# A change to a kernel

A Trainium2 kernel in raw Bass. Each change is traced through the code before it is run; then its result is given, and at the end why.

## The inputs

From the reference program:

~~~python
D_MODEL = 1024
BATCH = 1
SEQ = 256
DEPTH = 2
DEC_BATCH = 8
DEC_SEQ = 1
PAST_LEN = 256
PAGE_SIZE = 128
N_A_LAYERS = DEPTH // 2
N_B_LAYERS = DEPTH - N_A_LAYERS
N_DENSE = (DEPTH + 1) // 2
N_MOE = DEPTH // 2
GLA_HEADS = 4
GLA_KEY_DIM = D_MODEL // 2
GLA_VAL_DIM = D_MODEL
GLA_DK = GLA_KEY_DIM // GLA_HEADS
GLA_DV = GLA_VAL_DIM // GLA_HEADS
GLA_GATE_RANK = 16
GLA_GATE_NORM = 16.0
GLA_CHUNK = 64
GLA_IN_DIM = 2 * GLA_KEY_DIM + 2 * GLA_VAL_DIM + GLA_GATE_RANK
SB_HEADS = 16
SB_HEAD_DIM = D_MODEL // SB_HEADS
SB_QBLOCK = 128
SB_BIAS_INIT = -7.0
D_FF = 2816
N_EXPERTS = 8
TOP_K = 2
D_FF_EXPERT = 3584
EPS = 1e-6
kernel_name = "yoco_gla_stickbreaking_adaln_decoder_step"
~~~

The reference program's inputs, by name, type and shape:

~~~text
x_prompt: float32 [1, 256, 1024]
x_sample: float32 [8, 1, 1024]
cache_k: float32 [20, 128, 16, 64]
cache_v: float32 [20, 128, 16, 64]
state_gla: float32 [1, 8, 4, 128, 256]
page_table: int32 [8, 2]
c_prompt: float32 [1, 1024]
c_sample: float32 [8, 1024]
ada_w: float32 [2, 1024, 6144]
ada_b: float32 [2, 6144]
norm_mix: float32 [2, 1024]
norm_ffn: float32 [2, 1024]
gla_w_in: float32 [1, 1024, 3088]
gla_w_gate2: float32 [1, 16, 512]
gla_b_gate: float32 [1, 512]
gla_norm: float32 [1, 256]
gla_w_out: float32 [1, 1024, 1024]
kv_norm: float32 [1024]
kv_ada_w: float32 [1024, 2048]
kv_ada_b: float32 [2048]
kv_w: float32 [1024, 2048]
sb_w_q: float32 [1, 1024, 1024]
sb_b: float32 [1, 16]
sb_w_out: float32 [1, 1024, 1024]
ffn_w_gate_up: float32 [1, 1024, 5632]
ffn_w_down: float32 [1, 2816, 1024]
moe_w_router: float32 [1, 1024, 8]
moe_b_router: float32 [1, 8]
moe_w_gate_up: float32 [1, 8, 1024, 7168]
moe_w_down: float32 [1, 8, 3584, 1024]
final_norm: float32 [1024]
final_ada_w: float32 [1024, 2048]
final_ada_b: float32 [2048]
~~~

## The kernel

This version passes the check below. Parts that the changes do not touch are left out, as marked.

~~~python
from contextlib import ExitStack
import concourse.bass as bass
from concourse import mybir
ALU = mybir.AluOpType
ACT = mybir.ActivationFunctionType
AX = mybir.AxisListType
F32 = mybir.dt.float32
F32R = mybir.dt.float32r
U32 = mybir.dt.uint32
I32 = mybir.dt.int32
P = 128
D = 1024
# ... lines 13 to 19 left out
STRIP = 32
STRIPS = P // STRIP
# ... lines 22 to 27 left out
FF, FE, NE = 2816, 3584, 8
# ... lines 29 to 39 left out
CAP = 96
ROUNDS = 3
OUT = D // (ROUNDS + 1)
# ... lines 43 to 87 left out
UP_TILES = 4 * HALF_TILES
DOWN_CHUNKS = (4, 4, 4, 4, 3, 3, 3, 3)
PER_E = UP_TILES + len(DOWN_CHUNKS)
# ... lines 91 to 115 left out
def build(nc, A, O, cap=CAP):
    y_prompt, y_sample, k_prompt, v_prompt, gla_prompt, k_sample, v_sample, gla_sample = O
    ctx = ExitStack()
    with ctx:
        def sb(name, shape, dt=F32):
            return ctx.enter_context(nc.sbuf_tensor(name, shape, dt))
        def sem(name):
            return ctx.enter_context(nc.semaphore(name))
# ... lines 124 to 149 left out
        before = sb("before", [P, P])
# ... lines 151 to 157 left out
        c_pad = sb("c_pad", [P, KC, STRIP])
        ada_row = sb("ada_row", [P, 2, 512])
        psum = ctx.enter_context(nc.psum_tensor("psum", [P, 8 * 512], F32))
        pb = [psum[:, i * 512:(i + 1) * 512] for i in range(8)]
        stages = ctx.enter_context(ExitStack())
        def st_sb(stage, name, shape, dt=F32):
            return stage.enter_context(nc.sbuf_tensor(name, shape, dt))
# ... lines 165 to 184 left out
        q_pad, _ = piece(0, [P, GH, NB * STRIP])
# ... lines 186 to 232 left out
        zs, at = piece(at, [P, PAGES, NB, STRIP], work3)
# ... lines 234 to 270 left out
        place = st_sb(over_h_tok, "place", [P, ROUNDS, T])
# ... lines 272 to 286 left out
        row_bc = st_sb(gathered, "row_bc", [P, 3, D])
# ... lines 288 to 293 left out
        silu_e = st_sb(gathered, "silu_e", [P, ROUNDS * 512])
        act_e = st_sb(gathered, "act_e", [P, ROUNDS * 512])
        y_e = st_sb(gathered, "y_e", [P, D])
        y_g = st_sb(gathered, "y_g", [P, D])
# ... lines 298 to 301 left out
        last_kept = y_g[0:KC, 0:3 * P]
# ... lines 303 to 311 left out
        def sel(b):
            return ident[0:NB, b:b + 1].to_broadcast([NB, P])
        S = {}
# ... lines 315 to 317 left out
        named("consts", "c_zero", "small_loaded", "c_loaded", "x_loaded", "vec_turned", "vec_kept",
# ... lines 319 to 336 left out
              "tile_used", "xe_turned", "xe_act_kept", "xe_dve_kept", "gate_up_kept", "e_silu",
              "y_e_kept",
# ... lines 339 to 341 left out
        for general, sparse in (("gateT_done", "once_turned"),
                             ("gateT_kept", "once_kept"),
                             ("gbc_done", "last_gains"),
                             ("gbc_kept", "y_kept_free"),
                             ("gate_half_done", "y_g_kept"),
# ... lines 347 to 349 left out
                             ("gated_ready", "back_turned"),
# ... lines 351 to 403 left out
        def expert_landed(eng, it, j):
            eng.wait_ge(e_loaded[j % E_RING], it * (PER_E // E_RING * 16) + (E_LAND0[j % E_RING] + 16 * (j // E_RING + 1)))
# ... lines 406 to 420 left out
        def _(eng):
# ... lines 422 to 465 left out
            def load(j, it):
                expert, i = it + j // PER_E, j % PER_E
# ... lines 468 to 473 left out
                else:
                    n = DOWN_CHUNKS[i - UP_TILES]
                    lo = sum(DOWN_CHUNKS[:i - UP_TILES]) * P
                    width = OUT
# ... lines 478 to 487 left out
            with eng.Fori(0, NE - 1) as it:
                for j in range(E_RING, PER_E + E_RING):
                    to, src = load(j, it)
                    value = eng.snap(it * PER_E + (j - E_RING + 1))
                    eng.wait_ge(S["tile_used"], value)
                    eng.dma_start(to, src).then_inc(e_loaded[j % E_RING], 16)
            for j in range(E_RING, PER_E):
                to, src = load(j, NE - 1)
                eng.wait_ge(S["tile_used"], (NE - 1) * PER_E + (j - E_RING + 1))
                eng.dma_start(to, src).then_inc(e_loaded[j % E_RING], 16)
        @block.gpsimd
        def _(eng):
# ... lines 500 to 522 left out
            for g in range(STRIPS):
                lo = g * STRIP
                eng.tensor_copy(of_sample[lo:lo + STRIP, :], ident[lo:lo + STRIP, lo + STRIP - NB:lo + STRIP]).then_inc(S["consts"], 1)
# ... lines 526 to 562 left out
            for g in range(STRIPS):
                lo, at0 = g * STRIP, g % 2 * 2 + g // 2
                eng.wait_ge(S["att_consts"], 4 + 2 * g)
                eng.tensor_copy(own[lo:lo + STRIP, :],
                                ident[lo:lo + STRIP, lo + g % 2 * 8:lo + g % 2 * 8 + 8]).then_inc(S["att_consts"], 1)
                eng.wait_ge(S["att_consts"], 5 + 2 * g)
                eng.memset(sel_own[lo:lo + STRIP, at0:at0 + 1], 1.0).then_inc(S["att_consts"], 1)
# ... lines 570 to 600 left out
            def send_outputs(to, of):
                to = to[:, :]
                strip = of[CAP:P, 0:ROUNDS * OUT].rearrange("p (r c) -> p r c", r=ROUNDS)
                eng.dma_start(to[:, 0:ROUNDS * OUT], of[0:CAP, 0:ROUNDS * OUT]).then_inc(S["y_e_sent"], 16)
                eng.dma_start(to[:, ROUNDS * OUT:D].rearrange("(r p) c -> p r c", p=STRIP), strip).then_inc(S["y_e_sent"], 16)
# ... lines 606 to 610 left out
            with eng.If(busiest <= cap):
                eng.wait_ge(S["last_sent"], 16)
                for n in range(3):
                    eng.dma_start(row_bc[:, n, :], last_rows[n].partition_broadcast(P)).then_inc(S["last_spread"], 16)
# ... lines 615 to 617 left out
                eng.nop().then_inc(S["y_kept_free"], 1)
                for e in range(NE - 1):
                    eng.wait_ge(S["xe_turned"], 2 * (e + 2))
                    expert_rows(min(e + 2, NE - 1))
                    eng.wait_ge(S["y_e_kept"], e + 1)
                    send_outputs(expert_out[e * CAP:(e + 1) * CAP, :], y_e)
                    eng.wait_ge(S["y_e_sent"], 32 * (e + 1))
                    eng.nop().then_inc(S["y_kept_free"], 1)
# ... lines 626 to 642 left out
        def _(eng):
# ... lines 644 to 666 left out
            def ada_strips(i, half):
                whole = len(ADA_PARTS[PART_OF[i]]) > 1
                for g in range(STRIPS):
                    at = half * STRIPS + g
                    k = 2 * (i - FIRST_OF[i]) + half if whole else at
                    last = eng.matmul(part_bank(i)[g * STRIP:(g + 1) * STRIP, :], c_pad[:, k, :],
# ... lines 673 to 793 left out
            def turn_kv_s():
                eng.wait_ge(S["scores_kept"], 1)
                for g in range(GH):
                    to = pb[7][g * STRIP:(g + 1) * STRIP, :]
                    eng.matmul(to[:, 0:P], big[:, GH + g, T - STRIP:T], ident[:], start=True, stop=True)
                    for a in range(2):
                        last = eng.matmul(to[:, (a + 1) * P:(a + 2) * P], big[:, 8 + 2 * g + a, T - STRIP:T], ident[:], start=True, stop=True)
                last.then_inc(S["kvs_turned"], 1)
            def updates(c):
# ... lines 803 to 808 left out
                half = slice(c % 2 * C, c % 2 * C + C)
# ... lines 810 to 814 left out
            def outputs(t):
                eng.wait_ge(S["state_ready"], 3 + t)
                for g in range(GH):
                    for c in (2 * t, 2 * t + 1):
                        half = slice(c % 2 * C, c % 2 * C + C)
                        last = eng.matmul(pb[4 + 2 * t + g // 2][half, (g % 2) * DV:(g % 2 + 1) * DV], st[half, t * GH + g, :],
                                          vtok[half, t, g * DV:(g + 1) * DV], start=True, stop=c == 0)
                    for c in (2 * t, 2 * t + 1):
                        half = slice(c % 2 * C, c % 2 * C + C)
# ... lines 824 to 827 left out
            def outer(b):
                for g in range(GH):
                    rows_g = slice(g * STRIP, (g + 1) * STRIP)
# ... lines 831 to 843 left out
            def outputs_s(b):
# ... lines 845 to 848 left out
                for g in range(GH):
                    last = eng.matmul(pb[4][g * STRIP:(g + 1) * STRIP, 0:DV], q_pad[:, g, b * STRIP:(b + 1) * STRIP],
# ... lines 851 to 937 left out
            def z_products(g):
# ... lines 939 to 941 left out
                heads = [slice(a * SD, (a + 1) * SD) for a in range(2)]
                for a in range(2):
                    eng.matmul(to[a][:, 0:384], sixty_fourth[:], bias_r[:, 2 * g + a:2 * g + a + 1].to_broadcast([P, 384]),
                               start=True, stop=False, skip_group_check=True)
                for a in range(2):
                    eng.matmul(to[a][:, 0:256].rearrange("p (s t) -> p s t", s=2), ident_r[:],
                               never[:].unsqueeze(1).to_broadcast([P, 2, P]), start=False, stop=False, skip_group_check=True)
# ... lines 949 to 964 left out
            def values(g):
# ... lines 966 to 969 left out
                v = [slice(D + (2 * g + a) * SD, D + (2 * g + a + 1) * SD) for a in range(2)]
# ... lines 971 to 975 left out
            def values_s(i):
# ... lines 977 to 981 left out
                for page in range(PAGES):
                    for g in range(STRIPS):
                        a, odd = g % 2, g // 2
                        lo = (odd * 2 + page) * D + a * 512
                        last = eng.matmul(pb[5][g * STRIP:(g + 1) * STRIP, :], zs[:, page, 2 * i + odd, :], vt[:, lo:lo + 512],
# ... lines 987 to 1084 left out
            with eng.If(busiest <= cap):
# ... lines 1086 to 1096 left out
                def up_rounds(outs, tokens, j, k, width, first, stop):
                    pieces = expert_cols(j, k, 0, 4 * width).rearrange("p (c s i) -> p c s i", c=4, s=4)
                    for r in range(ROUNDS):
                        for s in range(4):
                            last = eng.matmul(outs[r][s * STRIP:(s + 1) * STRIP, :].rearrange("p (c i) -> p c i", c=4),
                                              tokens[:, r * STRIP:(r + 1) * STRIP], pieces[:, :, s, :], start=first, stop=stop,
                                              skip_group_check=True)
                    return last
                def rounds(outs, tokens, j, k, width, first, stop, opens):
                    for r in range(ROUNDS):
                        start = first and r in opens
                        w, rest = expert_cols(j, k, r * width, width), expert_cols(j, k, ROUNDS * width, width)
                        for g in range(ROUNDS):
                            strip = slice(g * STRIP, (g + 1) * STRIP)
                            eng.matmul(outs[r][strip, :], tokens[:, strip], w, start=start, stop=stop, skip_group_check=True)
                        last = eng.matmul(outs[r][CAP:P, :], tokens[:, r * STRIP:(r + 1) * STRIP], rest, start=start, stop=stop,
                                          skip_group_check=True)
                    return last
                down_outs = [psum[:, 6 * 512 + r * OUT:6 * 512 + (r + 1) * OUT] for r in range(ROUNDS)]
# ... lines 1116 to 1121 left out
                        for j in range(4):
                            last = eng.transpose(pb[bank][:, j * P:(j + 1) * P], x[:, 4 * a + j, t * P:(t + 1) * P], ident[:])
                        last.then_inc(S["once_turned"], 1)
                def turn_place():
                    eng.wait_ge(S["rows_placed"], 6)
                    eng.wait_ge(S["once_kept"], 1)
                    for t in range(TT):
                        n = TOK[t]
                        eng.transpose(pb[2][0:CAP, t * P:t * P + n], place_tok[0:n, t, :], ident[0:n, 0:n])
                    for s in range(ROUNDS):
                        for t in range(TT):
                            n = TOK[t]
                            at0 = (s // 2) * T + t * P
                            last = eng.matmul(pb[2 + s % 2][CAP:P, at0:at0 + n] if s < 2 or t < 1 else
                                              pb[3][CAP:P, T + (t - 1) * P:T + (t - 1) * P + n],
                                              place_tok[0:n, t, s * STRIP:(s + 1) * STRIP], ident[0:n, 0:n],
                                              start=True, stop=True, skip_group_check=True)
                    last.then_inc(S["once_turned"], 1)
                def turn_early_s():
                    eng.wait_ge(S["x_final"], 3)
                    for k in range(KC):
                        last = eng.transpose(pb[4][:, k * NB:(k + 1) * NB], back[2][0:NB, 1, k * P:(k + 1) * P], ident[0:NB, 0:NB])
                    last.then_inc(S["back_turned"], 1)
                def last_samples():
                    eng.wait_ge(S["y_e_kept"], NE)
                    for k in range(KC):
                        to = pb[5][:, k * NB:(k + 1) * NB]
                        if k < 2 * ROUNDS:
                            last = eng.matmul(to, y_e[0:CAP, k * P:(k + 1) * P], place[0:CAP, 0, TP:T], start=True, stop=True)
                            continue
                        for s in range(ROUNDS):
                            at0 = s * OUT + (k - 2 * ROUNDS) * P
                            last = eng.matmul(to, y_e[CAP:P, at0:at0 + P], place[CAP:P, s, TP:T], start=s == 0, stop=s == ROUNDS - 1)
                    last.then_inc(S["back_turned"], 1)
                def last_tokens(t):
# ... lines 1157 to 1164 stand in the diff
                    last.then_inc(S["back_turned"], 1)
                turn_x()
                turn_place()
                eng.wait_ge(S["expert_rows"], 16)
                turn_rows(6)
                eng.wait_ge(S["once_kept"], 5)
                eng.wait_ge(S["rows_placed"], 7)
                for e in range(NE):
                    eng.wait_ge(S["xe_act_kept"], e + 1)
                    eng.wait_ge(S["xe_dve_kept"], e + 1)
                    for j in range(PER_E):
                        if j < UP_TILES:
                            half, s, tile = j // (2 * HALF_TILES), j % (2 * HALF_TILES) // HALF_TILES, j % HALF_TILES
                            if tile == 0 and s == 0 and e + half >= 1:
                                eng.wait_ge(S["e_silu"], 2 * e + half)
                            if tile == 0 and s == 1 and e + half >= 1:
                                eng.wait_ge(S["gate_up_kept"], 2 * e + half)
                            if tile == 0 and s == 1 and e + half == 0:
                                eng.wait_ge(S["rows_placed"], 5)
                            expert_landed(eng, e, j)
                            width = HALVES[half][1]
                            outs = [pb[3 * s + r][:, 0:width] for r in range(ROUNDS)]
                            for n in range(2):
                                k = 2 * tile + n
                                last = up_rounds(outs, xe[:, k, :], j, n, width, k == 0, k == KC - 1)
                        else:
                            i = j - UP_TILES
                            if i in (0, 4):
                                eng.wait_ge(S["at_kept"], 2 * e + 1 + i // 4)
                            if i == 0 and e >= 1:
                                eng.wait_ge(S["y_e_kept"], e)
                            expert_landed(eng, e, j)
                            for k in range(DOWN_CHUNKS[i]):
                                c = sum(DOWN_CHUNKS[:i]) + k
                                last = rounds(down_outs, at[:, c, :], j, k, OUT, c == 0, c == FEC - 1, opens=(0, 2))
                        last.then_inc(S["tile_used"], 1)
                        if j == ROWS_TURN_AT and e + 1 < NE:
                            eng.wait_ge(S["expert_rows"], 16 * (e + 2))
# ... lines 1203 to 1213 stand in the diff
                last.then_inc(S["hs_turned"], 1)
            with eng.Else():
                eng.wait_ge(S["expert_rows"], 16)
                eng.wait_ge(S["down_kept"], 1)
                for t in range(TT):
                    n = TOK[t]
                    last = eng.transpose(pb[4][0:NE, t * P:t * P + n], gate_tok[0:n, t, :], ident[0:n, 0:n])
                last.then_inc(S["gateT_done"], 1)
                eng.wait_ge(S["gateT_kept"], 1)
                for e in range(NE):
                    if e >= 2:
                        eng.wait_ge(S["gbc_kept"], e - 1)
                    eng.matmul(pb[6 + e % 2][:, 0:T], sel(e), gateT[:], start=True, stop=True).then_inc(S["gbc_done"], 1)
                def up_columns(j, k, chunk, n):
                    return expert_cols(j, k, chunk // n * n * P, n * P).rearrange("p (c n) -> p n c", n=n)[:, chunk % n, :]
                with eng.Fori(0, NE) as it:
                    for part in range(4):
                        half, s = part // 2, part % 2
                        tiles = range(part * HALF_TILES, (part + 1) * HALF_TILES)
                        for j in tiles:
                            expert_landed(eng, it, j)
# ... lines 1235 to 1268 left out
        def _(eng):
# ... lines 1270 to 1274 left out
            def split(m, late=False):
# ... lines 1276 to 1285 left out
                eng.copy(unit(w_hi, kind, m, ks), quarter(slot(kind, i), kind, m % 4, ks)).then_inc(S["hi_ready"], 1)
# ... lines 1287 to 1293 left out
            eng.copy(c_pad[:, :, 0:NC9], pb[5][:, 0:P].rearrange("p (k c) -> p k c", c=16)[:, :, 0:NC9]).then_inc(S["c_kept"], 1)
            def ada_copy(i):
# ... lines 1296 to 1301 left out
                eng.copy(ada_row[:, part % 2, :], part_bank(i)).then_inc(S["ada_copied"], 1)
# ... lines 1303 to 1319 left out
            def high_part(k):
# ... lines 1321 to 1323 left out
                eng.activation(hh[:, k, 0:TP], x_scaled[:, k, 0:TP], ACT.Identity, bias=mod[:, SHIFT[MIX0] + k, 0:1],
                               scale=gain[:, MIX0, k, 0:1]).then_inc(S["hh_ready"], 1)
# ... lines 1326 to 1331 left out
            eng.copy(hh[:, :, TP:T], h[:, :, TP:T]).then_inc(S["hsh_ready"], 1)
# ... lines 1333 to 1338 left out
            def norm(m, splits=True, during=(), after=None):
# ... lines 1340 to 1352 left out
                if m in SHORT:
                    eng.wait_ge(S["hs_ready"], m + 1)
                    eng.copy(hh[:, :, TP:T], h[:, :, TP:T]).then_inc(S["hsh_ready"], 1)
# ... lines 1356 to 1364 left out
                for k in range(KC + 1):
                    if k < KC:
                        eng.wait_ge(S["scaled"], m * KC + k + 1)
                        eng.activation(h[:, k, 0:TP], h[:, k, 0:TP], ACT.Identity, bias=mod[:, SHIFT[m] + k, 0:1],
                                       scale=gain[:, m, k, 0:1]).then_inc(S["h_ready"], 1)
                    if splits and k >= 1:
# ... lines 1371 to 1373 left out
                        eng.copy(hh[:, k - 1, :], h[:, k - 1, :]).then_inc(S["hh_ready"], 1)
# ... lines 1375 to 1384 left out
            eng.copy(rT, pb[5][0:GR, 0:T]).then_inc(S["r_kept"], 1)
            def log_sigmoid():
# ... lines 1387 to 1393 left out
                link(eng.activation(t_abs, t_abs, ACT.Exp, scale=-1.0))
# ... lines 1395 to 1399 left out
            def keep_v(t):
                eng.wait_ge(S["v_turned"], t + 1)
                eng.copy(vtok[:, t, 0:512], pb[4])
                eng.copy(vtok[:, t, 512:D], pb[5])
                eng.copy(ktok[:, t, :], pb[6]).then_inc(S["v_kept"], 1)
            for i in range(24):
                if i == 4:
                    log_sigmoid()
                if 11 <= i < 19:
                    if i == 11:
                        eng.wait_ge(S["args_ready"], 1)
                    eng.activation(*factors[i - 11], ACT.Exp, scale=1.0 / 16.0).then_inc(S["exps_ready"], 1)
                got = block("gla_in", i)
                if i < 4:
                    ins = eng.activation(big[:, i, :], got, ACT.Copy, scale=float(DK) ** -0.5)
                else:
                    ins = eng.copy(big[:, i, :], got)
# ... lines 1417 to 1419 left out
                if i == 22:
                    eng.wait_ge(S["kvs_turned"], 1)
                    eng.copy(rows_kv, pb[7][:, 0:3 * P]).then_inc(S["kvs_kept"], 1)
            def scale_o(t):
# ... lines 1424 to 1429 left out
                eng.activation(root, root, ACT.Sqrt, bias=tiny[:], scale=1.0 / DV).then_inc(S["o_root"], 1)
                eng.wait_ge(S["o_rstd"], t + 1)
                for g in range(GH):
                    last = eng.activation(o_tok[:, t, g * DV:(g + 1) * DV], got[g], ACT.Copy, scale=ss_o[:, t * GH + g:t * GH + g + 1])
# ... lines 1434 to 1442 left out
            for b in range(NB):
                if b in BESIDE_STATES:
                    ada(4 * BESIDE_STATES[b], 4 * BESIDE_STATES[b] + 4)
                if b in (4, 6):
                    t = b // 6
                    eng.wait_ge(S["o_gated"], 2 * t + 2)
                    eng.copy(by_half(hh, t), by_half(h, t)).then_inc(S["o_hi"], 1)
# ... lines 1450 to 1454 left out
            eng.activation(root, root, ACT.Sqrt, bias=tiny[:], scale=1.0 / DV).then_inc(S["o_root"], 1)
            eng.wait_ge(S["o_rstd"], 3)
            eng.activation(o_s, pb[4][:, 0:DV], ACT.Copy, scale=root).then_inc(S["os_scaled"], 1)
            eng.wait_ge(S["o_gated"], 6)
            eng.copy(hh[:, :, TP:T], h[:, :, TP:T]).then_inc(S["hh_ready"], KC)
# ... lines 1460 to 1465 left out
            for i in range(FFC + 1):
# ... lines 1467 to 1474 left out
                if i >= 1:
                    eng.wait_ge(S["kept_dve"], empt[BLOCK_AT["ffn_up", 2 * i - 2]][1])
                    eng.copy(act_hi[:, i - 1, :], act32[:, (i - 1) % 2, :]).then_inc(S["act_hi_ready"], 1)
# ... lines 1478 to 1480 left out
            for i in range(8):
                eng.activation(kvq[:, 16 + i, :], block("sb_q", i), ACT.Copy, scale=float(SD) ** -0.5).then_inc(S["kept_act"], 1)
            norm(KV)
            eng.wait_ge(S["qs_turned"], 1)
            eng.copy(qs_tok[:, 0:512], pb[4][0:NB, :])
            eng.copy(qs_tok[:, 512:D], pb[5][0:NB, :]).then_inc(S["qs_kept"], 1)
            def keep_kv(i):
                t, q = TURNS[i]
                eng.wait_ge(S["kv_turned"], i + 1)
                eng.copy(kvtok[0:TOK[t], t, q * 512:(q + 1) * 512], pb[6 + i % 2][0:TOK[t], :]).then_inc(S["kv_kept"], 1)
            for i in range(16):
                eng.copy(kvq[:, i, :], block("kv", i)).then_inc(S["kept_act"], 1)
# ... lines 1493 to 1495 left out
            z_banks = lambda g: psum[:, 2 * (g % 2) * 512:(2 * (g % 2) + 2) * 512].rearrange("p (a c) -> p a c", a=2)[:, :, 0:384]
            def soft(g):
# ... lines 1498 to 1502 left out
                link(eng.activation(lg, lg, ACT.Exp, scale=-1.0))
# ... lines 1504 to 1510 left out
            for g in range(G + 1):
# ... lines 1512 to 1516 left out
                if g >= 1:
                    eng.wait_ge(S["pv_done"], g)
                    eng.copy(hh[:, g - 1, 0:TP], pb[4][:, 0:TP]).then_inc(S["hh_ready"], 1)
                if g in ADA_DURING:
                    ada(4 * ADA_DURING[g], 4 * ADA_DURING[g] + 4, ends=g == G - 1)
                if g == 1:
                    eng.wait_ge(S["abs_s"], 1)
                    link(eng.activation(ls, ls, ACT.Exp, scale=-1.0))
# ... lines 1525 to 1531 left out
            eng.copy(hh[:, :, TP:T], rows_s).then_inc(S["os_hi"], 1)
# ... lines 1533 to 1537 left out
            eng.copy(lg8[:], pb[4][0:NE, 0:T]).then_inc(S["lg_kept"], 1)
            def keep_h_tok(i):
                t, a = i // 2, i % 2
                eng.wait_ge(S["h_tok_turned"], i + 1)
                eng.copy(h_tok[0:TOK[t], t, a * 512:(a + 1) * 512], pb[6 + i % 2][0:TOK[t], :]).then_inc(S["h_tok_kept"], 1)
# ... lines 1543 to 1558 left out
            with eng.If(busiest <= cap):
                def keep_rows(count, bank=3):
                    eng.wait_ge(S["xe_turned"], count)
                    eng.copy(xe[:, 0:4, :], pb[bank][:, 0:4 * CAP].rearrange("p (k c) -> p k c", k=4)).then_inc(S["xe_act_kept"], 1)
                eng.wait_ge(S["once_turned"], 1)
                eng.copy(last_kept, pb[2][0:KC, 0:3 * P]).then_inc(S["once_kept"], 1)
                eng.wait_ge(S["once_kept"], 1)
                eng.dma_start(last_rows.rearrange("n (k p) -> k n p", p=P),
                              last_kept.rearrange("k (n p) -> k n p", n=3)).then_inc(S["last_sent"], 16)
                for i in range(4):
                    eng.wait_ge(S["once_turned"], i + 2)
                    eng.copy(x_tok[:, i // 2, i % 2 * 512:(i % 2 + 1) * 512], pb[(0, 1, 4, 5)[i]]).then_inc(S["once_kept"], 1)
                keep_rows(1, 6)
                def one_expert(it):
                    for half in range(2):
                        width = HALVES[half][1]
                        eng.wait_ge(S["tile_used"], it * PER_E + (half * 2 + 1) * HALF_TILES)
                        if half == 1:
                            eng.wait_ge(S["gate_up_kept"], it * 2 + 1)
                        eng.activation(silu_e[:, 0:ROUNDS * width].rearrange("p (r c) -> p r c", r=ROUNDS),
                                       psum[:, 0:ROUNDS * 512].rearrange("p (r c) -> p r c", r=ROUNDS)[:, :, 0:width],
                                       ACT.Silu).then_inc(S["e_silu"], 1)
                def keep_y(it):
                    eng.wait_ge(S["tile_used"], it * PER_E + PER_E)
                    eng.wait_ge(S["y_kept_free"], it + 1)
                    eng.copy(y_e[:, 0:ROUNDS * OUT], psum[:, 6 * 512:6 * 512 + ROUNDS * OUT]).then_inc(S["y_e_kept"], 1)
                with eng.Fori(0, NE - 1) as it:
                    one_expert(it)
                    keep_rows(it * 2 + 3)
                    keep_y(it)
                one_expert(NE - 1)
                eng.preload_act_table_set("sqrt_and_others")
                keep_y(NE - 1)
                def root_of(t):
                    eng.wait_ge(S["x_final"], 4 + t)
                    link(eng.activation(ring[0][:, t * D:(t + 1) * D], x_tok[:, t, :], ACT.Square, accum_out=square_sum[:, t:t + 1]))
                    eng.activation(square_sum[:, t:t + 1], square_sum[:, t:t + 1], ACT.Sqrt, bias=tiny[:],
                                   scale=1.0 / D).then_inc(S["root_final"], 1)
# ... lines 1597 to 1611 stand in the diff
                for e in range(NE):
                    eng.wait_ge(S["gbc_done"], e + 1)
                    eng.copy(gate_bc[:, e, :], pb[6 + e % 2][:, 0:T]).then_inc(S["gbc_kept"], 1)
                with eng.Fori(0, NE) as it:
                    for n in range(FEC):
                        if n == 0:
                            eng.wait_ge(S["down_kept"], it * 64 + 1)
                        eng.wait_ge(S["gate_half_done"], it * FEC + (n + 1))
                        eng.activation(act_m[:, n, :], pb[n % 2][:, 0:T], ACT.Silu).then_inc(S["pair_silu"], 1)
                eng.wait_ge(S["experts_done"], 1)
                norm(FINAL, splits=False)
                for i in range(6):
                    t, a = i // 2, i % 2
                    eng.wait_ge(S["y_turned"], i + 1)
                    eng.copy(ytok[0:TOK[t], t, a * 512:(a + 1) * 512], pb[4 + i % 2][0:TOK[t], :]).then_inc(S["y_kept"], 1)
        @block.vector
        def _(eng):
            steps = [0]
            def link(ins):
                steps[0] += 1
                ins.then_inc(S["dve_step"], 1)
# ... lines 1633 to 1650 left out
            def ada_add(i):
# ... lines 1652 to 1655 left out
                if len(blocks) > 1:
                    n = 2 if split_source(i) else 4
                    for b in range(0, 4, n):
                        cols = slice(4 * blocks[b], 4 * (blocks[b] + n))
                        got = part_bank(i).rearrange("p (k g c) -> p g k c", k=4, c=STRIP)[:, b:b + n, :, 0:NC9]
                        last = eng.tensor_tensor(mod[:, cols, :].rearrange("p (g k) c -> p g k c", g=n), got,
                                                 vec_a[:, cols].rearrange("p (g k) -> p g k", g=n).unsqueeze(3)
                                                 .to_broadcast([P, n, 4, NC9]), ALU.add)
# ... lines 1664 to 1666 left out
                to, got = mod[:, 4 * o:4 * o + 4, :], part_bank(i).rearrange("p (k g c) -> p k c g", k=4, c=STRIP)
                link(eng.tensor_reduce(to, got[:, :, 0:NC9, :], AX.X, ALU.add))
                eng.tensor_tensor(to, to, vec_a[:, 4 * o:4 * o + 4].unsqueeze(2).to_broadcast([P, 4, NC9]),
# ... lines 1670 to 1689 left out
            def gain_half(a):
                ks = slice(4 * a, 4 * a + 4)
                eng.wait_ge(S["ada_kept"], 2 * a + 2)
                eng.scalar_tensor_tensor(gain[:, MIX0, ks, :], mod[:, SCALE[MIX0] + 4 * a:SCALE[MIX0] + 4 * a + 4, :], 1.0,
                                         vec_b[:, GAIN[MIX0] + 4 * a:GAIN[MIX0] + 4 * a + 4].unsqueeze(2).to_broadcast([P, 4, NC9]),
# ... lines 1695 to 1710 left out
            link(eng.tensor_tensor(hs_in, x[:, :, TP:T], rstd[:, TP:T].unsqueeze(1).to_broadcast([P, KC, NB]), ALU.mult))
# ... lines 1712 to 1733 left out
            def norm(m):
                eng.wait_ge(S["ada_kept"], ADA_NEEDED[m])
                eng.scalar_tensor_tensor(gain[:, m, :, :], mod[:, SCALE[m]:SCALE[m] + KC, :], 1.0,
                                         vec_b[:, GAIN[m]:GAIN[m] + KC].unsqueeze(2).to_broadcast([P, KC, NC9]),
# ... lines 1738 to 1745 left out
                link(eng.tensor_tensor(hs, x[:, :, TP:T], rstd[:, TP:T].unsqueeze(1).to_broadcast([P, KC, NB]), ALU.mult))
# ... lines 1747 to 1796 left out
            mid = cum[:, :, HALF // 2 - 1:HALF // 2].to_broadcast([P, 32, HALF])
# ... lines 1798 to 1800 left out
            seam = halves[:, :, 0, HALF - 1:HALF].to_broadcast([P, 16, HALF])
# ... lines 1802 to 1805 left out
            eng.tensor_tensor(ke.rearrange("p h t -> p (h t)").rearrange("p (u t) -> p u t", u=16),
                              chunks[:, :, C - 1:C].to_broadcast([P, 16, C]), chunks, ALU.subtract)
# ... lines 1808 to 1827 left out
            eng.tensor_copy(q_pad[:, :, 0:NB * STRIP:STRIP + 1], big[:, 0:GH, TP:T]).then_inc(S["q_pad_ready"], 1)
            eng.wait_ge(S["scores_done"], 1)
            got = pb[7].rearrange("p (u t) -> p u t", t=C)
            eng.tensor_tensor(st[:, :, HALF:C], got[:, :, HALF:C], upto[:, HALF:C].unsqueeze(1).to_broadcast([P, 8, HALF]), ALU.mult)
            for lo in (0, C):
                last = eng.tensor_tensor(st[lo:lo + HALF, :, 0:HALF], got[lo:lo + HALF, :, 0:HALF],
                                         upto[lo:lo + HALF, 0:HALF].unsqueeze(1).to_broadcast([HALF, 8, HALF]), ALU.mult)
            last.then_inc(S["scores_kept"], 1)
            eng.wait_ge(S["kvs_kept"], 1)
            eng.tensor_tensor(k_rows, rows_kv[:, 0:P].unsqueeze(1).to_broadcast([P, NB, DK]),
                              of_sample[:].unsqueeze(2).to_broadcast([P, NB, DK]), ALU.mult).then_inc(S["k_rows_ready"], 1)
            def next_state(c):
                eng.wait_ge(S["u_done"], c + 1)
                u = psum[:, (4 + c % 2 * 2) * 512:(6 + c % 2 * 2) * 512].rearrange("p (g v) -> p g v", g=GH)
# ... lines 1842 to 1978 left out
            z_banks = lambda g: psum[:, 2 * (g % 2) * 512:(2 * (g % 2) + 2) * 512].rearrange("p (a c) -> p a c", a=2)[:, :, 0:384]
# ... lines 1980 to 1990 left out
            def own_values(i):
# ... lines 1992 to 1994 left out
                eng.tensor_tensor(own_v, pb[5].rearrange("p (h d) -> p h d", h=8),
                                  own.unsqueeze(2).to_broadcast([P, 8, SD]), ALU.mult).then_inc(S["own_ready"], 1)
            for g in range(G + 1):
# ... lines 1998 to 2007 left out
                if g == 0:
                    eng.wait_ge(S["z_s_ready"], NB)
                    link(eng.tensor_tensor(as_rows(z_of_s), as_rows(z_of_s), sb_bias[:].unsqueeze(1).to_broadcast([P, PAGES * NB, SH]),
# ... lines 2011 to 2030 left out
            eng.tensor_copy(token_r[:], token_no[:].unsqueeze(2).to_broadcast([P, TT, 2]))
# ... lines 2032 to 2045 left out
            per_expert = lambda v: v.unsqueeze(2).to_broadcast([P, TT, NE])
            experts = iota[:, 0:NE].unsqueeze(1).to_broadcast([P, TT, NE])
# ... lines 2048 to 2059 left out
            def pick_rows(lo, hi):
                n = (hi - lo) * TT
                return eng.tensor_tensor(picks[:, lo * TT:hi * TT, :], slot_no[:].unsqueeze(1).to_broadcast([P, n, CAP]),
                                         slot_m[:, lo:hi, :].rearrange("p e t -> p (e t)").unsqueeze(2).to_broadcast([P, n, CAP]),
# ... lines 2064 to 2079 left out
            with eng.If(busiest <= cap):
                branched = steps[0]
                eng.wait_ge(S["ada_kept"], ADA_NEEDED[FINAL])
                eng.scalar_tensor_tensor(gain[:, FINAL, :, :], mod[:, SCALE[FINAL]:SCALE[FINAL] + KC, :], 1.0,
                                         vec_b[:, GAIN[FINAL]:GAIN[FINAL] + KC].unsqueeze(2).to_broadcast([P, KC, NC9]),
# ... lines 2085 to 2087 left out
                link(eng.tensor_tensor(slot_of_hit[:, 1, :, :], slot_f[:], hit2[:], ALU.mult))
                link(eng.tensor_reduce(slot_sum[:], slot_of_hit[:].rearrange("p c t e -> p (c t) e"), AX.X, ALU.add))
                link(eng.tensor_scalar(slot_sum[:], slot_sum[:], ELSEWHERE, None, ALU.add))
                for c in range(2):
                    eng.tensor_scalar(with_last[:, c, :], top_f[:, :, c], float(NE - 1), None, ALU.is_equal)
                link(eng.tensor_tensor(row_gap[:], slot_sum[:, TT:2 * TT], slot_sum[:, 0:TT], ALU.subtract))
                for c, w in enumerate((w1, w2)):
                    eng.tensor_tensor(w_early[:, c, :], with_last[:, c, :], w[:, 0:TT], ALU.mult)
                link(eng.tensor_tensor(row_move[:], with_last[:], row_gap[:].unsqueeze(1).to_broadcast([P, 2, TT]), ALU.mult))
                eng.tensor_tensor(slot_sum[:, 0:TT], slot_sum[:, 0:TT], row_move[:, 0, :], ALU.add)
                eng.tensor_tensor(slot_sum[:, TT:2 * TT], slot_sum[:, TT:2 * TT], row_move[:, 1, :], ALU.subtract)
                link(eng.tensor_tensor(w_last[:], w_early[:, 0, :], w_early[:, 1, :], ALU.add))
                for c, w in enumerate((w1, w2)):
                    eng.tensor_tensor(w_early[:, c, :], w[:, 0:TT], w_early[:, c, :], ALU.subtract)
                eng.tensor_copy(row_back[:], slot_sum[:])
                for t in range(TT):
                    eng.tensor_scalar(place_tok[:, t, :], slot_no[:], slot_m[:, NE - 1, t:t + 1], w_last[:, t:t + 1],
                                      ALU.is_equal, ALU.mult)
                eng.wait_ge(S["rows_found"], 2)
                eng.tensor_copy(row_from[0:CAP, 1:NE], pb[3][0:CAP, 2:2 * NE].rearrange("p (e n) -> p e n", n=2)[:, :, 0]).then_inc(S["rows_placed"], 2)
                def keep_rows(count, bank=4):
                    eng.wait_ge(S["xe_turned"], count)
# ... lines 2110 to 2120 stand in the diff
                eng.tensor_copy(place[CAP:P, 0, :], pb[2][CAP:P, 0:T])
                eng.tensor_copy(place[CAP:P, 1, :], pb[3][CAP:P, 0:T])
                eng.tensor_copy(place[CAP:P, 2, 0:P], pb[2][CAP:P, T:T + P])
                eng.tensor_copy(place[CAP:P, 2, P:T], pb[3][CAP:P, T:T + T - P]).then_inc(S["rows_placed"], 1)
                keep_rows(2, 7)
                eng.wait_ge(S["last_spread"], 48)
                def early(t):
                    n = TOK[t]
                    eng.wait_ge(S[f"y_back{t}"], 32)
                    if t == 2:
                        to = back[2][0:n, 1, :]
                        link(eng.tensor_scalar(to, to, w_early[0:n, 1, t:t + 1], None, ALU.mult))
                        eng.scalar_tensor_tensor(to, back[2][0:n, 0, :], w_early[0:n, 0, t:t + 1], to,
                                                 ALU.mult, ALU.add).then_inc(S["x_final"], 1)
                        return
                    first, second = back[t][:, 0, :], back[t][:, 1, :]
                    link(eng.tensor_scalar(second, second, w_early[:, 1, t:t + 1], None, ALU.mult))
                    link(eng.scalar_tensor_tensor(first, first, w_early[:, 0, t:t + 1], second, ALU.mult, ALU.add))
                    link(eng.tensor_tensor(first, first, row_bc[:, 0, :], ALU.mult))
                    eng.tensor_tensor(x_tok[:, t, :], x_tok[:, t, :], first, ALU.add).then_inc(S["x_final"], 1)
                def one_expert(it, between=((), ())):
                    for half in range(2):
                        width = HALVES[half][1]
                        by_round = lambda v: v[:, 0:ROUNDS * width].rearrange("p (r c) -> p r c", r=ROUNDS)
                        eng.wait_ge(S["tile_used"], it * PER_E + (half + 1) * 2 * HALF_TILES)
                        eng.wait_ge(S["e_silu"], it * 2 + (half + 1))
                        if half == 1:
                            eng.wait_ge(S["at_kept"], it * 2 + 1)
                        eng.tensor_tensor(by_round(act_e), by_round(silu_e),
                                          psum[:, 3 * 512:6 * 512].rearrange("p (r c) -> p r c", r=ROUNDS)[:, :, 0:width],
                                          ALU.mult).then_inc(S["gate_up_kept"], 1)
                        eng.wait_ge(S["gate_up_kept"], it * 2 + (half + 1))
                        lo, n = HALVES[half][0] // P, width // STRIP
                        for r in range(ROUNDS):
                            turned = eng.transpose(at[:, lo:lo + n, r * STRIP:(r + 1) * STRIP].rearrange("p (c k) t -> p c k t", c=4),
                                                   act_e[:, r * width:(r + 1) * width].rearrange("p (c i k) -> p c k i", c=4, i=STRIP))
                        turned.then_inc(S["at_kept"], 1)
                        for also in between[half]:
                            also()
                with eng.Fori(0, NE - 1) as it:
                    one_expert(it)
                    keep_rows(it * 2 + 4)
                xs, hs = x[:, :, TP:T], h[:, :, TP:T]
                def add_samples(bank):
                    got = pb[bank][:, 0:KC * NB].rearrange("p (k b) -> p k b", b=NB)
                    link(eng.tensor_tensor(tmp8[:], got, mod[:, GATE[FFN1]:GATE[FFN1] + KC, 1:NC9], ALU.mult))
                    link(eng.tensor_tensor(xs, xs, tmp8[:], ALU.add))
# ... lines 2168 to 2177 stand in the diff
                    eng.tensor_tensor(scaled_x[:, t, :], x_tok[:, t, :], row_bc[:, 1, :], ALU.mult)
                def finish(t):
                    eng.wait_ge(S["root_final"], t + 1)
# ... lines 2181 to 2201 stand in the diff
                link(eng.tensor_tensor(slot_of_hit[:, 0, :, :], hit2[:], per_expert(w2[:, 0:TT]), ALU.mult))
                eng.tensor_tensor(gate_tok[:], gate_tok[:], slot_of_hit[:, 0, :, :], ALU.add).then_inc(S["down_kept"], 1)
                eng.wait_ge(S["gbc_kept"], NE)
                with eng.Fori(0, NE) as it:
                    for n in range(FEC):
                        if n in (0, 16):
                            eng.wait_ge(S["pair_silu"], it * FEC + (16 if n == 0 else FEC))
                            eng.nop().then_inc(S["tile_used"], HALF_TILES)
                        eng.wait_ge(S["pair_done"], it * FEC + (n + 1))
                        eng.tensor_tensor(gated[:, n % 2, :], pb[2 + n % 2][:, 0:T], gate_bc[:, it, :],
                                          ALU.mult).then_inc(S["gated_ready"], 1)
                        eng.wait_ge(S["gated_ready"], it * FEC + (n + 1))
                        eng.wait_ge(S["pair_silu"], it * FEC + (n + 1))
                        eng.tensor_tensor(act_m[:, n, :], act_m[:, n, :], gated[:, n % 2, :],
                                          ALU.mult).then_inc(S["pair_kept"], 1)
                        if n in (15, FEC - 1):
                            eng.nop().then_inc(S["tile_used"], HALF_TILES)
                    for n in range(64):
                        eng.wait_ge(S["down_done"], it * 64 + (n + 1))
                        eng.wait_ge(S["down_kept"], it * 64 + (n + 1))
                        add_to_x(pb[n % 4], n % 8, GATE[FFN1], S["down_part"], it * 64 + (n + 1)).then_inc(S["down_kept"], 1)
                        if n % 8 == 7:
                            eng.nop().then_inc(S["tile_used"], 1)
# ... lines 2225 to 2229 left out
def kernel(**inputs):
# ... lines 2231 to 2240 left out
    outs = [nc.dram_tensor(f"out_{i}", s, F32, kind="ExternalOutput").ap() for i, s in enumerate(_OUTS)]
# ... lines 2242 to 2244 left out
~~~

## The check

Each version is built for the chip and then run in the instruction-level simulator with its race detector on. The run must end, and the outputs must be finite and agree with the reference within bounds. A version can fail by a data race, a semaphore race, a deadlock, NaN or inf, wrong values, a read of memory that it has not written, or a refusal by the build. The simulator fills memory that was never written with NaN and refuses most reads of bytes that still belong to an earlier tile.

## Change 1, to the kernel above

~~~diff
--- before.py
+++ after.py
@@ -1157,8 +1157,9 @@
                     tokens = slice(t * P, (t + 1) * P)
                     eng.wait_ge(S["y_g_kept"], 1)
                     eng.matmul(pb[2 * t], place[0:CAP, 0, tokens], y_g[0:CAP, 0:512], start=True, stop=True)
+                    eng.wait_ge(S["y_g_kept"], 2)
                     eng.matmul(pb[2 * t + 1][:, 0:OUT], place[0:CAP, 0, tokens], y_g[0:CAP, 512:512 + OUT], start=True, stop=True)
-                    eng.wait_ge(S["y_g_kept"], 2)
+                    eng.wait_ge(S["y_g_kept"], 3)
                     for s in range(ROUNDS):
                         last = eng.matmul(pb[2 * t + 1][:, OUT:2 * OUT], place[CAP:P, s, tokens], y_g[CAP:P, s * OUT:(s + 1) * OUT],
                                           start=s == 0, stop=s == ROUNDS - 1)
@@ -1203,11 +1204,11 @@
                             turn_rows(3)
                         if j == EARLY_AT and e + 1 == NE:
                             turn_early_s()
+                last_tokens(0)
+                last_tokens(1)
                 last_samples()
-                last_tokens(0)
                 eng.wait_ge(S["ss_s"], 1)
                 eng.matmul(pb[7][:, 0:NB], ones[:], squares_s[:], start=True, stop=True).then_inc(S["sum_s"], 1)
-                last_tokens(1)
                 eng.wait_ge(S["hs_final"], 1)
                 for k in range(KC):
                     last = eng.transpose(pb[5 + k // 4][0:NB, k % 4 * P:(k % 4 + 1) * P], h[:, k, TP:T], ident[:])
@@ -1597,15 +1598,15 @@
                 def put_out(t):
                     eng.wait_ge(S["y_final"], t + 1)
                     eng.dma_start(y_prompt[0, t * P:(t + 1) * P, :], x_tok[:, t, :]).then_inc(S["y_stored"], 16)
+                root_of(0)
+                root_of(1)
+                put_out(0)
                 eng.wait_ge(S["sum_s"], 1)
                 eng.activation(squares_s[:], pb[7][:, 0:NB], ACT.Sqrt, bias=tiny[:], scale=1.0 / D).then_inc(S["root_s"], 1)
-                root_of(0)
-                root_of(1)
+                put_out(1)
                 eng.wait_ge(S["hs_turned"], 1)
                 link(eng.copy(y_e[0:NB, :], psum[0:NB, 5 * 512:7 * 512]))
                 eng.dma_start(y_sample.rearrange("b s d -> (b s) d"), y_e[0:NB, :]).then_inc(S["y_stored"], 16)
-                put_out(0)
-                put_out(1)
             with eng.Else():
                 eng.wait_ge(S["gateT_done"], 1)
                 eng.copy(gateT[:], pb[4][0:NE, 0:T]).then_inc(S["gateT_kept"], 1)
@@ -2110,11 +2111,13 @@
                     eng.tensor_copy(xe[:, 4:KC, :], pb[bank][:, 0:4 * CAP].rearrange("p (k c) -> p k c", k=4)).then_inc(S["xe_dve_kept"], 1)
                 def gate_rows():
                     most_cols = ROUNDS * OUT
-                    eng.tensor_tensor(y_g[0:CAP, 0:most_cols], y_e[0:CAP, 0:most_cols], row_bc[0:CAP, 0, 0:most_cols],
-                                      ALU.mult).then_inc(S["y_g_kept"], 1)
-                    strip = [v[CAP:P, 0:most_cols].rearrange("p (r c) -> p r c", r=ROUNDS) for v in (y_g, y_e)]
-                    return eng.tensor_tensor(strip[0], strip[1], row_bc[CAP:P, 0, most_cols:D].unsqueeze(1)
-                                             .to_broadcast([STRIP, ROUNDS, OUT]), ALU.mult)
+                    y_p = psum[:, 6 * 512:6 * 512 + most_cols]
+                    for cols in (slice(0, 512), slice(512, most_cols)):
+                        eng.tensor_tensor(y_g[0:CAP, cols], y_p[0:CAP, cols], row_bc[0:CAP, 0, cols],
+                                          ALU.mult).then_inc(S["y_g_kept"], 1)
+                    strip = [v[CAP:P, 0:most_cols].rearrange("p (r c) -> p r c", r=ROUNDS) for v in (y_g, y_p)]
+                    eng.tensor_tensor(strip[0], strip[1], row_bc[CAP:P, 0, most_cols:D].unsqueeze(1)
+                                      .to_broadcast([STRIP, ROUNDS, OUT]), ALU.mult).then_inc(S["y_g_kept"], 1)
                 eng.wait_ge(S["once_turned"], 6)
                 eng.wait_ge(S["h_rows_sent"], 16 * TT)
                 eng.tensor_copy(place[0:CAP, 0, :], pb[2][0:CAP, 0:T])
@@ -2168,10 +2171,10 @@
                 one_expert(NE - 1, ((lambda: early(0), lambda: early(1)), (lambda: early(2),)))
                 eng.wait_ge(S["back_turned"], 1)
                 add_samples(4)
-                eng.wait_ge(S["y_e_kept"], NE)
-                gate_rows().then_inc(S["y_g_kept"], 1)
+                eng.wait_ge(S["tile_used"], NE * PER_E)
+                gate_rows()
                 def add_last(t):
-                    eng.wait_ge(S["back_turned"], 3 + t)
+                    eng.wait_ge(S["back_turned"], 2 + t)
                     eng.tensor_tensor(x_tok[:, t, :], psum[:, t * D:(t + 1) * D], x_tok[:, t, :], ALU.add).then_inc(S["x_final"], 1)
                 def scale(t):
                     eng.wait_ge(S["x_final"], 4 + t)
@@ -2181,21 +2184,21 @@
                     link(eng.reciprocal(square_sum[:, t:t + 1], square_sum[:, t:t + 1]))
                     eng.scalar_tensor_tensor(x_tok[:, t, :], scaled_x[:, t, :], square_sum[:, t:t + 1], row_bc[:, 2, :],
                                              ALU.mult, ALU.add).then_inc(S["y_final"], 1)
-                eng.wait_ge(S["back_turned"], 2)
+                add_last(0)
+                scale(0)
+                add_last(1)
+                finish(0)
+                scale(1)
+                eng.wait_ge(S["back_turned"], 4)
                 add_samples(5)
                 link(eng.tensor_tensor(tmp8[:], xs, xs, ALU.mult))
                 eng.tensor_reduce(squares_s[:], tmp8[:].rearrange("p k b -> p b k"), AX.X, ALU.add).then_inc(S["ss_s"], 1)
-                add_last(0)
+                finish(1)
                 eng.wait_ge(S["root_s"], 1)
                 link(eng.reciprocal(squares_s[:], squares_s[:]))
                 link(eng.tensor_tensor(hs, xs, squares_s[:].unsqueeze(1).to_broadcast([P, KC, NB]), ALU.mult))
                 link(eng.tensor_tensor(hs, hs, gain[:, FINAL, :, 1:NC9], ALU.mult))
                 eng.tensor_tensor(hs, hs, mod[:, SHIFT[FINAL]:SHIFT[FINAL] + KC, 1:NC9], ALU.add).then_inc(S["hs_final"], 1)
-                scale(0)
-                add_last(1)
-                scale(1)
-                finish(0)
-                finish(1)
             with eng.Else():
                 steps[0] = branched
                 eng.tensor_tensor(gate_tok[:], hit[:], per_expert(w1[:, 0:TT]), ALU.mult)
~~~

### Trace

1. The diff, hunk by hunk.
 - PE `last_tokens(t)`: the `y_g_kept` waits go from 1, 2 to 1, 2, 3. It touches banks 2t and 2t+1, `place` and `y_g`.
 - PE tail: `last_tokens(0)`, `last_tokens(1)`, then `last_samples()`. This renumbers `back_turned`.
 - Scalar tail: `root_of(0)`, `root_of(1)` and `put_out(0)` move before the `sum_s` wait, and `put_out(1)` before `hs_turned`.
 - Vector `gate_rows`: the source changes from `y_e` (SBUF) to `y_p` (PSUM), with three writes and three increments.
 - Vector: the wait `y_e_kept >= NE` becomes `tile_used >= NE * PER_E`, and `add_last` waits for `2 + t`.
 - Vector tail: reordered; `add_samples(5)` waits for `back_turned` 4.

2. Shapes. `OUT = 1024 // 4 = 256` and `most_cols = 768`. `y_p = psum[:, 3072:3840]` is all of bank 6 and the first 256 columns of bank 7, the area `down_outs` fills. The slices 0:512 and 512:768 lie in banks 6 and 7. Each instruction has one PSUM input and one SBUF input; VectorE may read PSUM with one such input. The strip starts at partition 96 in all three operands. The operands are legal.

3. Does `y_g_kept` count properly? Vector increments to 1 after `y_g[0:96, 0:512]`, 2 after `[0:96, 512:768]`, 3 after `[96:128, 0:768]`. PE reads 0:512 after 1, 512:768 after 2, and the strips `y_g[CAP:P, ...]` after 3. One engine increments, in its order. For t = 1 all waits are already met. This closes.

4. Does `back_turned` count properly? `turn_early_s` gives 1, `last_tokens(0)` 2, `last_tokens(1)` 3, `last_samples` 4. `add_samples(4)` waits for 1, `add_last(t)` for 2 and 3, `add_samples(5)` for 4. All agree.

5. Are banks 0 to 3 free when `last_tokens(0)` no longer follows the `y_e_kept` wait in `last_samples`? Scalar's last `Silu` reads banks 0 to 2 and increments `e_silu` to 16. Vector's `one_expert(NE - 1)` waits for `it * 2 + (half + 1)` = 16 before its multiply, and `gate_rows` follows. PE's wait on `y_g_kept` 1 thus covers the Silu. Vector's own read of bank 3 is also before that increment, and PE already waited for `at_kept` 16. Closed.

6. Is there a cycle? `last_tokens` needs only `gate_rows`, which needs PE's last tile. `add_last(0)` makes `x_final` 4; scalar `root_of(0)` gives `root_final` 1. `add_last(1)` makes 5, and `root_of(1)` gives 2. `finish(0)` needs `root_final` 1 and gives `y_final` 1, so `put_out(0)` proceeds. `last_samples` needs `y_e_kept` 8, which scalar gave in `keep_y(NE - 1)` before the tail. `ss_s` lets PE issue the bank 7 sum; `sum_s` lets scalar give `root_s`. Vector's `finish(1)` before `root_s` needs `root_final` 2, already given. `put_out(1)` gets `y_final` 2 from it. `hs_final`, then `hs_turned`, finish the chain. No cycle.

7. Does moving `scale(0)` and `finish(0)` forward hurt `scaled_x`? Its allocation is left out. Before, `scale` could already run beside `last_tokens(1)` reading `place` and `y_g`, and the arithmetic on `xs`, `tmp8` and `squares_s` does not name it. `finish(0)` goes through `link(eng.reciprocal(...))` between `scale` and the use of `scaled_x`. `square_sum` columns 0 and 1 are separate between the engines. No fault appears in the printed lines.

8. Later writers of banks 5 to 7. The bank 7 `squares_s` matmul waits for `ss_s`, after vector's reads, and PE has passed `y_e_kept` NE, after scalar's. The transposes into banks 5 and 6 wait for `hs_final`, after `add_samples(5)`. The final scalar write to `y_e[0:NB, :]` follows `hs_turned`, hence `last_samples`' reads. These close.

9. Now the new PSUM source. Who else accesses banks 6 and 7 after the last down matmul? Scalar: `eng.wait_ge(S["tile_used"], it * PER_E + PER_E)`, `eng.wait_ge(S["y_kept_free"], it + 1)`, then `eng.copy(y_e[:, 0:ROUNDS * OUT], psum[:, 6 * 512:6 * 512 + ROUNDS * OUT])`. With it = 7 that waits for `tile_used` 8 * PER_E and reads the 128 partitions of the 768 columns. Vector waits for the same `tile_used` count and reads bank 6 on partitions 0:96, then bank 7, then both on 96:128.

10. Does anything order these two? The old `eng.wait_ge(S["y_e_kept"], NE)` did, and is removed. `back_turned` 1 comes from `turn_early_s`, which does not follow `keep_y(NE - 1)`. `y_kept_free` 8 comes from GpSimd after expert 6's `y_e` is sent, and does not involve `gate_rows`. Scalar does not wait for `y_g_kept`. So both engines are released by the same PE increment into bank 6, same quadrants. Both are reads, so no bytes change by ordinary memory rules; but the Trainium skill (PSUM) states that two engines in one bank and quadrant at once collide, ScalarE read with VectorE read included, and that colliding readers get wrong data.

11. Could timing always separate them? Vector has `add_samples(4)` before it, perhaps finished earlier, since `turn_early_s` runs within the last expert. Scalar preloads its table before `keep_y`, also before the last tile. Both then typically sit at the `tile_used` wait, so overlap is the expected schedule.

12. Weighing: counts, operands, bank reuse and the wait graph all close. The one open place is the unordered pair of reads of banks 6 and 7 by scalar `keep_y(NE - 1)` and vector `gate_rows`. It should be reported as a PSUM bank conflict if the detector treats read against read as the chip does; if it counts only pairs with a write, the version should run through with correct values. The forecast is the bank conflict, with real doubt on that point.

Verdict before the run: it fails with a data race (chance of passing: 45 in 100).

### Result

The version failed with a data race.

~~~text
PsumBankConflict: PSUM bank conflict (core 0): Activation READ(psum) and the earlier DVE READ(psum) both use PSUM bank 6, partitions 0-31, and nothing orders them: the earlier instruction is DVE instruction #673 and engine Activation is only synchronized with DVE instructions through #670.
Prior Instruction I-15454 : DVE TensorTensor wait:S[tile_used]>=192 out=[dt.float32@y_g_set:[[1024, 96], [1, 512]]] in=[dt.float32@psum_set+3072:[[4096, 96], [1, 512]], dt.float32@row_bc_set:[[3072, 96], [1, 512]]] op=AluOpType.mult  update:S[gate_half_done]++1
Current Instruction I-13995 : ACT TensorCopy wait:S[gbc_kept]>=8 out=[dt.float32@y_e_set:[[1024, 128], [1, 768]]] in=[dt.float32@psum_set+3072:[[4096, 128], [1, 768]]]  update:S[y_e_kept]++1
~~~

## Trying a fix

Steps 9 and 10 found this: DVE #673 is the first multiply of `gate_rows`, released by `tile_used` 192 = 8 * PER_E, and I-13995 is the copy in `keep_y(NE - 1)`. Holding that copy for `y_g_kept` 3 orders them and keeps the direct PSUM source.

~~~diff
--- before.py
+++ after.py
@@ -1590,4 +1590,5 @@
                 one_expert(NE - 1)
                 eng.preload_act_table_set("sqrt_and_others")
+                eng.wait_ge(S["y_g_kept"], 3)
                 keep_y(NE - 1)
                 def root_of(t):
~~~

The third increment of `y_g_kept` follows every `gate_rows` read of banks 6 and 7, so all three are ordered before the copy. `gate_rows` needs nothing from that copy, and `last_samples` still waits for `y_e_kept`, so no cycle appears. The remaining risk is a second fault hidden so far, chiefly the left-out allocation of `scaled_x`, now written before `last_samples` reads `y_e` and `place`. A pass is likely. Chance of passing: 84 in 100.

The patched version passed the check.

The run confirms that the copy and the three reads are ordered; it was not run on a chip. The patch cures the fault. The copy is one instruction over all partitions of both areas, and each `gate_rows` read shares a bank and quadrant with it, so it has to come before or after each of the three. The patch puts it after all of them. `last_samples` followed `gate_rows` already in change 1, through the waits of `last_tokens`. The forecast's "now written before `last_samples` reads" is too firm: `scale(0)` is only not ordered after those reads. Its worry over `scaled_x` guessed at left-out lines.

## Why change 1 failed

The deciding rule is on the PSUM page of the Trainium skill: ScalarE and VectorE need an order in one bank and quadrant, reads against reads included. The page measured error 1004 and wrong data for such reads when they overlap, so a run on a chip is open to both; this kernel on a chip is not run. Before the change, the `y_e_kept` wait put Vector after the copy, and Vector then read SBUF `y_e`.

The trace in hindsight. Step 10 decided it, with step 9's pair of reads. Recounted: `back_turned` 1 to 4, `e_silu` 2 × 8 = 16, `at_kept` 16 and `y_kept_free` 1 + 7 = 8 hold. The result settles the doubt in step 12: the detector does count read against read. Step 11's "overlap is the expected schedule" is a guess about timing that the report does not need, since it speaks of missing order. Step 7 rests partly on the left-out allocation of `scaled_x`; the patched version keeps that reordered tail and passes, which supports it in the simulator.

To carry over. When an operand moves from an SBUF copy to the PSUM it was copied from, and the copy runs on another engine than the new read, check that the two reads are still ordered. On trn2 two reads by Scalar and Vector in one bank and quadrant collide too when they run at the same time.
